# A change to a kernel

A Trainium2 kernel in Tile. Each change is traced through the code before it is run; then its result is given, and at the end why.

## The inputs

From the reference program:

~~~python
D_MODEL = 1024
BATCH = 1
SEQ = 1024
DEPTH = 1
CHUNK = 64
D_SHORT = D_MODEL
D_CONF = D_MODEL
SHORT_K = 3
CONF_K = 31
D_FF = -(-8 * D_MODEL // (3 * 256)) * 256
N_MOD = 6
EPS = 1e-6
LN_EPS = 1e-5
SPLITS = (D_SHORT, 2 * D_SHORT, 3 * D_SHORT,
          3 * D_SHORT + D_CONF, 3 * D_SHORT + 2 * D_CONF,
          3 * D_SHORT + 2 * D_CONF + D_MODEL)
D_IN = 3 * D_SHORT + 2 * D_CONF + 2 * D_MODEL
kernel_name = 'hybrid_shortconv_conformer_gated_block'
_drawn_inputs = setup_inputs
def setup_inputs(seed: int = 0) -> dict:
    key = jax.random.key(seed)
    ks = jax.random.split(key, 20)
    n = jax.random.normal
    d = D_MODEL
    return {
        'x': n(ks[0], (BATCH, SEQ, d), jnp.float32),
        'c': n(ks[1], (BATCH, d), jnp.float32),
        'w_ada': n(ks[2], (DEPTH, d, N_MOD * d), jnp.float32) * (0.5 * d ** -0.5),
        'b_ada': n(ks[3], (DEPTH, N_MOD * d), jnp.float32) * 0.02,
        'norm_mix_g': 1.0 + 0.05 * n(ks[4], (DEPTH, d), jnp.float32),
        'w_in': n(ks[5], (DEPTH, d, D_IN), jnp.float32) * d ** -0.5,
        'conv_short_w': n(ks[6], (DEPTH, SHORT_K, D_SHORT), jnp.float32) * SHORT_K ** -0.5,
        'w_short_out': n(ks[7], (DEPTH, D_SHORT, d), jnp.float32) * D_SHORT ** -0.5,
        'conv_conf_w': n(ks[8], (DEPTH, CONF_K, D_CONF), jnp.float32) * CONF_K ** -0.5,
        'conv_conf_b': n(ks[9], (DEPTH, D_CONF), jnp.float32) * 0.02,
        'conf_ln_g': 1.0 + 0.05 * n(ks[10], (DEPTH, D_CONF), jnp.float32),
        'conf_ln_b': n(ks[11], (DEPTH, D_CONF), jnp.float32) * 0.02,
        'w_conf_out': n(ks[12], (DEPTH, D_CONF, d), jnp.float32) * D_CONF ** -0.5,
        'w_o': n(ks[13], (DEPTH, d, d), jnp.float32) * d ** -0.5,
        'norm_ffn_g': 1.0 + 0.05 * n(ks[14], (DEPTH, d), jnp.float32),
        'w_ffn_in': n(ks[15], (DEPTH, d, 2 * D_FF), jnp.float32) * d ** -0.5,
        'w_ffn_out': n(ks[16], (DEPTH, D_FF, d), jnp.float32) * D_FF ** -0.5,
        'final_norm_g': 1.0 + 0.05 * n(ks[17], (d,), jnp.float32),
    }
def setup_inputs(seed=0):
    import zlib
    import numpy as np
    out = dict(_drawn_inputs(seed))
    spreads = {}
    factors = {'norm_mix_g': 3.012,
     'conv_conf_b': 25.169,
     'conf_ln_g': 46.514,
     'conf_ln_b': 64.0,
     'norm_ffn_g': 4.231}
    for name, (base, spread) in spreads.items():
        noise = np.random.default_rng([zlib.crc32(name.encode()), seed]).standard_normal(out[name].shape)
        drawn = base * np.exp(spread * noise) if base else spread * noise
        out[name] = __import__('jax').numpy.asarray(drawn.astype(out[name].dtype))
    for name, factor in factors.items():
        out[name] = (out[name] * factor).astype(out[name].dtype)
    return out
~~~

## The kernel

This version passes the check below.

~~~python
from contextlib import ExitStack
import numpy as np
import concourse.bass as bass
import concourse.tile as tile
from concourse import mybir
from concourse._compat import with_exitstack
F32 = mybir.dt.float32
F32R = mybir.dt.float32r
AF = mybir.ActivationFunctionType
ALU = mybir.AluOpType
P = 128
D = 1024
T = 1024
H = 512
KC = D // P
DFF = 2816
FC = DFF // P
SK = 3
CK = 31
EPS = 1e-6
LN_EPS = 1e-5
V_GMIX, V_GFFN, V_GFIN, V_LNG, V_LNB, V_CB = (8 * i for i in range(6))
V_SW = 48
V_CW = V_SW + SK * KC
V_ADA = V_CW + CK * KC
NV = V_ADA + 48
ADA_ORDER = [b for k in range(KC) for b in (8 + k, k)] + list(range(16, 48))
LEAD = 7
X1_AT = 2
AHEAD = 2
PAIRS = [
    ("p", 0), ("g", ("b", 2), ("b", 3)), ("p", 1), ("u", 3), ("q", 0), ("g", ("b", 4), ("b", 5)), ("p", 2), ("u", 4),
    ("p", 3), ("g", ("b", 6), ("b", 7)), ("q", 2), ("u", 5), ("p", 4), ("g", ("a", 0), ("a", 1)), ("p", 5), ("u", 6),
    ("q", 4), ("p", 6), ("p", 7), ("u", 7), ("q", 6), ("g", ("a", 2), ("a", 3)),
    ("g", ("a", 4), ("a", 5)), ("g", ("a", 6), ("a", 7)),
]
CONV_READS = 66
NORM_AT = 2
LAG = 2
POOL_LAST = (0, 3, 5)
PRODUCTS = "1265734"
GROUP, GROUPS = 3, 3
REST = 2 * GROUP * GROUPS
PIECES = [(0, 512), (512, 256), (768, 256)]
FILL = 264
@with_exitstack
def block_kernel(ctx: ExitStack, tc: tile.TileContext, xT, c, vecs, ada, w_first, w_plain, w_duals,
                 w_short, w_conf, w_o, w_fi, w_fo, w_last, outT):
    nc = tc.nc
    def pool(name, bufs, **kw):
        return ctx.enter_context(tc.tile_pool(name=name, bufs=bufs, **kw))
    def open_pool(name, bufs, stack=None, **kw):
        p = tc.tile_pool(name=name, bufs=bufs, reuse_waits="tile", **kw)
        return p, (stack.enter_context(p) if stack else p.__enter__())
    def close(*pools):
        for p, _ in reversed(pools):
            p.__exit__(None, None, None)
    cp = pool("const", 1)
    fill = pool("fill", 1)
    tp = pool("t", 58)
    rawp = pool("raw", 3)
    whp = pool("wh", 3)
    wlp = pool("wl", 3)
    psp = pool("ps", 6, space=bass.MemoryType.PSUM)
    ps2p = pool("ps2", 2, space=bass.MemoryType.PSUM)
    dram = pool("scratch", 1, space=bass.MemoryType.DRAM)
    gsp = pool("gs", 6)
    phase_1 = [open_pool("uc", 8), open_pool("diff", 1)]
    ucp, diffp = (p for _, p in phase_1)
    rawbp = pool("raw_b", 2, side="right")
    def ps_tile(name):
        return psp.tile([P, H], F32, tag="ps", name=name)
    def ps2_tile(name):
        return ps2p.tile([P, H], F32, tag="ps2", name=name)
    def hl_tile(name, dt=F32R):
        return tp.tile([P, H], dt, tag="t", name=name)
    def s_tile(name, dt=F32):
        return hl_tile(name, dt)
    def g_tile(name):
        return gsp.tile([P, H], F32, tag="gs", name=name)
    def f32(t):
        return t.bitcast(F32)
    halves = (slice(0, H), slice(H, T))
    nc.gpsimd.memset(fill.tile([P, FILL], F32, name="fill"), 0.0)
    vec = cp.tile([P, NV], F32, name="vec")
    cs = cp.tile([P, D], F32, name="cs")
    ones = cp.tile([P, P], F32, name="ones")
    nc.vector.memset(ones, 1.0)
    eps1 = cp.tile([P, 1], F32, name="eps1")
    nc.vector.memset(eps1, EPS)
    eps2 = cp.tile([P, 1], F32, name="eps2")
    nc.vector.memset(eps2, LN_EPS)
    mod = cp.tile([P, 48], F32, name="mod")
    aff1 = cp.tile([P, KC], F32, name="aff1")
    aff2 = cp.tile([P, KC], F32, name="aff2")
    wsum = cp.tile([P, CK // 2 * KC], F32, name="wsum")
    def col(base, k):
        return vec[:, base + k : base + k + 1]
    def modc(i):
        return mod[:, i : i + 1]
    raws = [rawp] * 3 + [rawbp] * 2
    def raw_tile(n=1024):
        raws.append(raws.pop(0))
        return raws[-1].tile([P, 1024], F32, tag="raw", name="raw")[:, :n]
    def load(src, n=1024):
        raw = raw_tile(n)
        nc.sync.dma_start(raw, src)
        return raw
    def weights(src, n=1024, after=(), lo_engine=nc.vector):
        return split_w(load(src, n), n, after, lo_engine)
    def split_w(raw, n, after=(), lo_engine=nc.vector):
        wh = whp.tile([P, 1024], F32R, tag="wh", name="wh")[:, :n]
        wl = wlp.tile([P, 1024], F32R, tag="wl", name="wl")[:, :n]
        with ExitStack() as order:
            for ins in after:
                order.enter_context(tc.issue_after(ins))
            nc.scalar.copy(wh, raw)
            lo_engine.tensor_tensor(wl, raw, f32(wh), ALU.subtract)
        return wh, wl
    def dual_units(mats, n, early=False, eng=nc.vector):
        a = {}
        def get(*blocks):
            for b in blocks:
                a[b] = load(mats[("11", "12", "21", "22").index(b)], n)
        def unit(m):
            if early:
                get(*{"1": ("11",), "2": ("12",), "6": ("21", "22", "11"), "3": ("12",), "4": ("22",)}.get(m, ()))
            elif m == "1":
                get("11", "12", "21", "22")
            if m in "12":
                return split_w(a["1" + m], n, (), eng)
            if m == "6":
                a["s1"] = a["22"] if early else raw_tile(n)
                eng.tensor_tensor(a["s1"], a["21"], a["22"], ALU.add)
                eng.tensor_tensor(a["21"], a["21"], a["11"], ALU.add)
                eng.tensor_tensor(a["11"], a["11"], a["s1"], ALU.add)
            elif m == "3":
                eng.tensor_tensor(a["12"], a["12"], a["11"], ALU.add)
            return split_w(a[{"6": "11", "5": "s1", "7": "21", "3": "12", "4": "22"}[m]], n, (), eng)
        return {m: (lambda m=m: unit(m)) for m in PRODUCTS}
    plan = [(w_first[k], LEAD * P) for k in range(KC)]
    plan += [(w_plain[0], 1024)]
    for d in range(len(PAIRS) // 2):
        units = dual_units([w_duals[d, m] for m in range(4)], 1024, eng=nc.gpsimd)
        plan += [units[m] for m in PRODUCTS]
    plan += [(w_short[k], 1024, (), nc.gpsimd) for k in range(KC)]
    plan += [(w[k], 1024) for w in (w_conf, w_o) for _ in range(2) for k in range(KC)]
    ready = []
    def next_w(ahead=AHEAD):
        fetch(ahead + 1)
        return ready.pop(0)
    def fetch(n):
        while plan and len(ready) < n:
            unit = plan.pop(0)
            ready.append(unit() if callable(unit) else weights(*unit))
    def modulation(i, raw=None):
        b = ADA_ORDER[i]
        if raw is None:
            raw = load(ada[i])
        else:
            nc.sync.dma_start(raw, ada[i])
        nc.vector.tensor_tensor_reduce(
            out=raw, in0=raw, in1=cs, scale=1.0, scalar=col(V_ADA, b),
            op0=ALU.mult, op1=ALU.add, accum_out=modc(b),
        )
    def affine(dst, k, sc, g):
        nc.vector.scalar_tensor_tensor(
            out=dst[:, k : k + 1], in0=modc(sc + k), scalar=1.0, in1=col(g, k),
            op0=ALU.add, op1=ALU.mult,
        )
    def mm3(outs, wsl, w, xs, first, last, again=False):
        wh, wl = w[0][:, wsl], w[1][:, wsl]
        for ps, (xh, xl) in zip(outs, xs):
            nc.tensor.matmul(ps, wh, xh, start=first, stop=False, skip_group_check=again)
            nc.tensor.matmul(ps, wh, xl, start=False, stop=False, skip_group_check=again)
        for ps, (xh, _) in zip(outs, xs):
            mm3.ins = nc.tensor.matmul(ps, wl, xh, start=False, stop=last, skip_group_check=again).ins
    def col_block(w, act, hs, name):
        outs = [ps_tile(f"{name}{h}") for h in hs]
        for k in range(KC):
            mm3(outs, slice(k * P, k * P + P), w, [act[k][h] for h in hs], k == 0, k == KC - 1)
        return outs
    def product(banks, m, t, evac=None, between=None, y_tile=ps2_tile):
        w = next_w()
        b = {"1": "x", "6": "x", "7": "x", "4": "x", "2": "y", "5": "z", "3": "z"}[m]
        n = len(t)
        for p in range(2):
            if m in "125":
                banks[b, p] = (y_tile if b == "y" else ps_tile)(b)
            ps = banks[b, p]
            for k in range(n):
                c0 = (p * n + k) * P
                mm3([ps], slice(c0, c0 + P), w, [t[k]], m in "125" and k == 0, k == n - 1, m in "6734")
            if evac:
                evac(p, m, ps)
            if between and p == 0:
                between()
    def split(src, tile_of, name):
        hi, lo = tile_of(name + "h", dt=F32R), tile_of(name + "l", dt=F32R)
        nc.scalar.copy(hi, src)
        split.ins = nc.vector.tensor_tensor(lo, src, f32(hi), ALU.subtract).ins
        return hi, lo
    def t_pair(name):
        return hl_tile(name + "h"), hl_tile(name + "l")
    def t_split(src, hi, lo):
        nc.scalar.copy(hi, src)
        nc.vector.tensor_tensor(lo, src, f32(hi), ALU.subtract)
    def minus(out, a, b):
        nc.vector.scalar_tensor_tensor(out=out, in0=a, scalar=-1.0, in1=b, op0=ALU.mult, op1=ALU.subtract)
    def rstd_start(ss, eps, name, n=H, tile_of=g_tile):
        r, t = tile_of(name + "r")[:, :n], tile_of(name + "t")[:, :n]
        ss = ss[:, :n]
        nc.scalar.activation(t, ss, AF.Ln, bias=eps)
        exp = nc.scalar.activation(r, t, AF.Exp, scale=-0.5)
        return ss, eps, r, t, exp.ins
    def rstd_end(ss, eps, r, t, exp):
        nc.vector.scalar_tensor_tensor(out=t, in0=r, scalar=-0.5, in1=r, op0=ALU.mult, op1=ALU.mult)
        nc.vector.scalar_tensor_tensor(out=t, in0=ss, scalar=eps, in1=t, op0=ALU.add, op1=ALU.mult)
        nc.vector.scalar_tensor_tensor(out=r, in0=t, scalar=1.5, in1=r, op0=ALU.add, op1=ALU.mult)
        return r
    def rstd(*args):
        return rstd_end(*rstd_start(*args))
    def load_ln(ins):
        with tc.issue_after(ins):
            nc.scalar.activation(cp.tile([P, 1], F32, name="ln"), ones[:, :1], AF.Ln)
    def modulate(src, r, scale, shift, name):
        begin = nc.vector.scalar_tensor_tensor(out=src, in0=src, scalar=scale, in1=r, op0=ALU.mult, op1=ALU.mult)
        hi, lo = hl_tile(name + "h"), hl_tile(name + "l")
        act = nc.scalar.activation(hi, src, AF.Identity, bias=shift)
        last = nc.vector.scalar_tensor_tensor(
            out=lo, in0=src, scalar=shift, in1=f32(hi), op0=ALU.add, op1=ALU.subtract
        )
        nc.scalar.activation(src, src, AF.Identity, bias=shift)
        modulate.ins = begin.ins, act.ins, last.ins
        return hi, lo
    def first_operands(act, n=2):
        return [(next_w(), act(k)) for k in range(n)]
    def row_blocks(act, n, name, ops=(), unit=lambda k: next_w()):
        outs = [(ps_tile if o < 6 else ps2_tile)(f"{name}{o}") for o in range(n)]
        ops = list(ops)
        for k in range(KC):
            if k == len(ops):
                xs = act(k)
                ops.append((unit(k), xs))
            if k == KC - 2:
                continue
            for o in range(n):
                for kk in range(KC - 2, KC) if k == KC - 1 else (k,):
                    w, xs = ops[kk]
                    mm3([outs[o]], slice(o * P, o * P + P), w, [xs], kk == 0, kk == KC - 1)
        return outs
    x = {}
    def squares_x(h):
        for k in range(KC):
            x[k, h] = s_tile(f"x{k}{h}")
            nc.sync.dma_start(x[k, h], xT[k, :, halves[h]])
            sq = g_tile("sq")
            nc.scalar.activation(sq, x[k, h], AF.Square, scale=1.0 / 32.0)
            if k == 0:
                acc = sq
            else:
                eng = nc.gpsimd if h else nc.vector
                eng.tensor_tensor(acc, acc, sq, ALU.add)
        return acc
    def norm_start(acc, name, n=H, tile_of=g_tile, ss_tile=ps_tile):
        ss = ss_tile("ss")
        nc.tensor.matmul(ss[:, :n], ones, acc, start=True, stop=True)
        return rstd_start(ss, eps1, name, n, tile_of)
    u = []
    gate_dram = {(b, j): dram.tile([P, T], F32, name=f"gate_{b}{j}") for b in "ab" for j in range(KC)}
    def uc_tile(name, n=T + CK - 1, dt=F32):
        return ucp.tile([P, T + CK - 1], dt, tag="uc", name=name)[:, :n]
    def u_tile(j):
        t = uc_tile(f"u{j}")
        nc.gpsimd.memset(t[:, : CK - 1], 0.0)
        return t
    def glu(j, h, gl, vc):
        if h == 0:
            u.append(u_tile(j))
        sig = g_tile("sig")
        nc.scalar.activation(sig, gl, AF.Sigmoid)
        nc.vector.tensor_tensor(u[j][:, CK - 1 + h * H : CK - 1 + (h + 1) * H], vc, sig, ALU.mult)
    def gate(b, j, h, ps):
        sig = g_tile("sig")
        nc.scalar.activation(sig, ps, AF.Sigmoid)
        nc.scalar.dma_start(gate_dram[b, j][:, halves[h]], sig)
    hT = [[None, None] for _ in range(KC)]
    rx_0 = rstd_end(*norm_start(squares_x(0), "rx0"))
    nc.sync.dma_start(cs, c.to_broadcast([P, D]))
    nc.sync.dma_start(vec, vecs)
    silu = nc.scalar.activation(cs, cs, AF.Silu)
    load_ln(silu.ins)
    def lead_w(k):
        return weights(w_first[k], LEAD * P, modulate.ins[:1], nc.gpsimd if k > X1_AT + 2 else nc.vector)
    def act_x(k, h):
        nonlocal rx_1
        if h == 0:
            with ExitStack() as after:
                if k:
                    after.enter_context(tc.issue_after(modulate.ins[0]))
                for i in range(2 * k, 2 * k + 2):
                    modulation(i, ucp.tile([P, T + CK - 1], F32, tag="uc", name="ada")[:, :D])
            affine(aff1, k, 8, V_GMIX)
        hT[k][h] = modulate(x[k, h], rx_1 if h else rx_0, aff1[:, k : k + 1], modc(k), f"h{k}{h}")
        if h == 0:
            if k == X1_AT:
                rx_1 = squares_x(1)
            elif k == X1_AT + 2:
                with tc.issue_after(mm3.ins), tc.issue_after(modulate.ins[1]):
                    rx_1 = norm_start(rx_1, "rx1", ss_tile=ps2_tile)
            elif k == X1_AT + 3:
                with tc.issue_after(modulate.ins[2]):
                    rx_1 = rstd_end(*rx_1)
        return hT[k][h]
    rx_1 = None
    for h in range(2):
        lead = row_blocks(lambda k: act_x(k, h), LEAD, "lead", **({} if h else {"unit": lead_w}))
        for j in range(LEAD // 2):
            glu(j, h, lead[2 * j], lead[2 * j + 1])
        gate("b", 0, h, lead[-1])
    KH = KC // 2
    th = {m: [None] * KH for m in PRODUCTS}
    t2 = []
    for k in range(KH):
        (b11, b12), (b21, b22) = ((x[i, 0], x[i, 1]) for i in (k, k + KH))
        th["1"][k], th["2"][k], th["3"][k] = hT[k][0], hT[k + KH][0], hT[k + KH][1]
        nc.vector.tensor_tensor(b11, b11, b12, ALU.subtract)
        t2 = hl_tile("t2", dt=F32)
        minus(t2, b11, b22)
        th["6"][k] = t_pair("t2")
        t_split(t2, *th["6"][k])
        minus(b21, t2, b21)
        nc.vector.tensor_tensor(b12, b22, b12, ALU.subtract)
    for h, ps in enumerate(col_block(next_w(), hT, (0, 1), "gb")):
        gate("b", 1, h, ps)
    for m, i, h in (("5", 0, 0), ("7", 0, 1), ("4", KH, 0)):
        for k in range(KH):
            th[m][k] = t_pair("t")
            t_split(x[k + i, h], *th[m][k])
    sc = [None] * KC
    q_dram = {}
    def q_store(j):
        for h in range(2):
            s = uc_tile("qs", T, F32R)
            nc.scalar.copy(s[:, :H], sc[j][:, halves[h]])
            nc.gpsimd.tensor_tensor(s[:, H:], sc[j][:, halves[h]], f32(s[:, :H]), ALU.subtract)
            q_dram[j, h] = dram.tile([P, T], F32, name=f"q{j}{h}")
            nc.sync.dma_start(q_dram[j, h], f32(s))
    def short_conv(j, p):
        sc[j] = uc_tile(f"sc{j}", T)
        nc.scalar.activation(sc[j], p[:, :T], AF.Copy, scale=col(V_SW, j))
        for s in range(1, SK):
            nc.vector.scalar_tensor_tensor(
                out=sc[j], in0=p[:, s : s + T], scalar=col(V_SW + s * KC, j), in1=sc[j], op0=ALU.mult, op1=ALU.add
            )
    reads = []
    def plus(out, ps, b):
        reads.append(nc.vector.tensor_tensor(out, ps, b, ALU.add).ins)
    def minus_times(out, a, b):
        nc.vector.scalar_tensor_tensor(out=out, in0=a, scalar=-1.0, in1=b, op0=ALU.mult, op1=ALU.mult)
    def win_evac(pairs):
        st = [{} for _ in pairs]
        def start(e, kind, j):
            if kind == "u":
                u.append(u_tile(j))
                e["b"] = [u[j][:, CK - 1 + h * H : CK - 1 + (h + 1) * H] for h in range(2)]
            elif kind == "p":
                e["p"] = uc_tile(f"p{j}", T + SK - 1)
                nc.gpsimd.memset(e["p"][:, : SK - 1], 0.0)
                e["b"] = [e["p"][:, SK - 1 + h * H : SK - 1 + (h + 1) * H] for h in range(2)]
            elif kind == "g":
                e["t"] = [uc_tile("sig", T) for _ in range(2)]
                e["b"], e["c"] = ([t[:, s] for s in halves] for t in e["t"])
        def evac(i, m, ps):
            kind, j, *rest = pairs[i]
            e = st[i]
            if m == "1":
                start(e, kind, j)
                if kind == "q":
                    e["b"] = [g_tile("m")]
            if m == "6" and kind == "q":
                e["b"].append(g_tile("v"))
            if m in "16":
                nc.scalar.copy(e["b"][m == "6"], ps)
            elif m in "23":
                h = m == "3"
                b = e["b"][h]
                plus(b, ps, b)
                if kind == "u" and h:
                    nc.vector.tensor_tensor(b, b, e["z"], ALU.mult)
                elif kind == "p" and h:
                    minus_times(b, e["z"], b)
                elif kind == "q":
                    nc.vector.tensor_tensor(sc[j][:, halves[h]], b, sc[j][:, halves[h]], ALU.mult)
                elif kind == "g":
                    nc.scalar.activation(b, b, AF.Sigmoid)
            elif m == "5":
                e["z"] = e["c"][1] if kind == "g" else g_tile("z")
                nc.scalar.copy(e["z"], ps)
            elif m == "7":
                plus(e["z"], ps, e["z"])
                if kind in "ug":
                    nc.scalar.activation(e["z"], e["z"], AF.Sigmoid, scale=-1.0)
                elif kind == "q":
                    minus_times(sc[j + 1][:, halves[1]], e["z"], sc[j + 1][:, halves[1]])
            else:
                if kind in "ug":
                    sig = e["c"][0] if kind == "g" else g_tile("sig")
                    nc.scalar.activation(sig, ps, AF.Sigmoid, scale=-1.0)
                if kind == "u":
                    nc.vector.tensor_tensor(e["b"][0], e["b"][0], sig, ALU.mult)
                elif kind == "p":
                    minus_times(e["b"][0], ps, e["b"][0])
                    short_conv(j, e["p"])
                elif kind == "q":
                    minus_times(sc[j + 1][:, halves[0]], ps, sc[j + 1][:, halves[0]])
                    for i in range(2):
                        q_store(j + i)
                else:
                    for g, t in zip((j, *rest), e["t"]):
                        nc.scalar.dma_start(gate_dram[g], t)
        return evac
    qT = [[None, None] for _ in range(KC)]
    def q_load(j, h):
        qT[j][h] = t_pair(f"q{j}{h}")
        for t, s in zip(qT[j][h], halves):
            nc.sync.dma_start(f32(t), q_dram[j, h][:, s])
    taps = vec[:, V_CW : V_CW + CK // 2 * 2 * KC].rearrange("p (j two k) -> p j two k", two=2, k=KC)
    nc.vector.tensor_tensor(wsum.rearrange("p (j k) -> p j k", k=KC), taps[:, :, 0], taps[:, :, 1], ALU.add)
    cv_dram = [dram.tile([P, T], F32, name=f"cv{j}") for j in range(KC)]
    NE = (T + CK - 1) // 2
    TAPS = CK // 2 * 3 + 2
    def conv(j):
        eo = u[j].rearrange("p (n two) -> p n two", two=2)
        ev, od = eo[:, :, 0], eo[:, :, 1]
        diff = diffp.tile([P, T + CK - 1], F32, tag="diff", name="diff")
        d, e = diff[:, :NE], diff[:, NE : 2 * NE - 1]
        with tc.issue_after(reads[j * CONV_READS // KC]):
            nc.vector.tensor_tensor(d, ev, od, ALU.subtract)
            nc.vector.tensor_tensor(e, ev[:, 1:], od[:, : NE - 1], ALU.subtract)
        a0, a1 = ps2_tile("c0"), ps2_tile("c1")
        n = 0
        def tap(out, src, s, wt, acc):
            nonlocal n
            n += 1
            with tc.issue_after(reads[(j * TAPS + n) * CONV_READS // (KC * TAPS)]):
                nc.vector.scalar_tensor_tensor(
                    out=out, in0=src[:, s : s + H], scalar=wt, in1=acc, op0=ALU.mult, op1=ALU.add
                )
        nc.scalar.activation(a0, od[:, :H], AF.Copy, scale=wsum[:, j : j + 1])
        for s in range(1, CK // 2 + 1):
            last = s == CK // 2
            tap(a0, od, s, col(V_CW + 2 * s * KC, j) if last else wsum[:, s * KC + j : s * KC + j + 1], a0)
        for s in range(CK // 2):
            tap(a1, e, s, col(V_CW + (2 * s + 1) * KC, j), a1 if s else a0)
        for s in range(CK // 2 + 1):
            tap(a0, d, s, col(V_CW + 2 * s * KC, j), a0)
        for i, a in enumerate((a0, a1)):
            nc.scalar.activation(eo[:, : H, i], a, AF.Identity, bias=col(V_CB, j))
        nc.scalar.dma_start(cv_dram[j], u[j][:, :T])
    cv = []
    def ln_mean():
        tot = diffp.tile([P, T + CK - 1], F32, tag="diff", name="tot")[:, :T]
        for j in range(KC):
            cv.append(uc_tile(f"cv{j}", T))
            nc.sync.dma_start(cv[j], cv_dram[j])
            if j:
                nc.vector.tensor_tensor(tot, tot if j > 1 else cv[0], cv[j], ALU.add)
        nc.vector.tensor_scalar(tot, tot, 1.0 / D, None, ALU.mult)
        for h in range(2):
            mps = ps_tile("mu")
            nc.tensor.matmul(mps, ones, tot[:, halves[h]], start=True, stop=True)
            nc.scalar.copy(tot[:, halves[h]], mps)
        return tot
    def ln_squares():
        sqs = [None, None]
        for j in range(KC):
            nc.vector.tensor_tensor(cv[j], cv[j], mu, ALU.subtract)
            for h in range(2):
                sq = g_tile("sq")
                nc.scalar.activation(sq, cv[j][:, halves[h]], AF.Square, scale=1.0 / 32.0)
                if j == 0:
                    sqs[h] = sq
                else:
                    nc.vector.tensor_tensor(sqs[h], sqs[h], sq, ALU.add)
        return sqs
    def ln_rstd(sqs):
        rl = []
        for h in range(2):
            vps = ps_tile("var")
            nc.tensor.matmul(vps, ones, sqs[h], start=True, stop=True)
            rl.append(rstd(vps, eps2, f"rl{h}"))
        return rl
    n_duals = len(PAIRS) // 2
    for d in range(n_duals):
        banks, evac = {}, win_evac(PAIRS[2 * d : 2 * d + 2])
        for i, m in enumerate(PRODUCTS):
            product(banks, m, th[m], evac, y_tile=ps_tile)
            if d == n_duals - 1:
                for n in range(4 * i, min(4 * i + 4, 2 * KC)):
                    q_load(n // 2, n % 2)
    for j in range(KC):
        conv(j)
    ma = {}
    for j in range(KC):
        for h, ps in enumerate(col_block(next_w(), qT, (0, 1), "ya")):
            ga = g_tile("ga")
            nc.gpsimd.dma_start(ga, gate_dram["a", j][:, halves[h]])
            ma[j, h] = s_tile(f"ma{j}{h}")
            nc.vector.tensor_tensor(ma[j, h], ps, ga, ALU.mult)
        if j == 1:
            mu = ln_mean()
            sqs = ln_squares()
        if j == 6:
            rl = ln_rstd(sqs)
        modulation(16 + j)
    def act_b(k, h):
        z = cv[k][:, halves[h]]
        nc.vector.tensor_tensor(z, z, rl[h], ALU.mult)
        nc.scalar.activation(z, z, AF.Silu, bias=col(V_LNB, k), scale=col(V_LNG, k))
        modulation(24 + KC * h + k)
        return split(z, s_tile, "zs")
    mg = [[None, None] for _ in range(KC)]
    def join(o, h, g):
        nc.vector.tensor_tensor(g, g, ma[o, h], ALU.add)
        mg[o][h] = split(g, hl_tile, f"mg{o}{h}")
    ops = ()
    for h in range(2):
        yb = row_blocks(lambda k: act_b(k, h), KC, "yb", ops)
        if h == 0:
            ops = first_operands(lambda k: act_b(k, 1))
        gs = []
        for o in range(KC):
            g = g_tile("gb")
            nc.gpsimd.dma_start(g, gate_dram["b", o][:, halves[h]])
            nc.vector.tensor_tensor(g, yb[o], g, ALU.mult)
            gs.append(g)
            if o >= 4:
                join(o - 4, h, gs[o - 4])
        for o in range(KC - 4, KC):
            join(o, h, gs[o])
    x1 = [None] * KC
    x1_dram = [dram.tile([P, T], F32, name=f"x1_dram{j}") for j in range(KC)]
    def mix(j, h):
        xr = g_tile("xr")
        nc.gpsimd.dma_start(xr, xT[j, :, halves[h]])
        (o,) = col_block(next_w(), mg, (h,), "mix")
        if h == 0:
            x1[j] = ucp.tile([P, T + CK - 1], F32, tag="uc", name=f"x1{j}")[:, :T]
        dst = x1[j][:, halves[h]]
        nc.vector.scalar_tensor_tensor(out=dst, in0=o, scalar=modc(16 + j), in1=xr, op0=ALU.mult, op1=ALU.add)
        nc.gpsimd.dma_start(x1_dram[j][:, halves[h]], dst)
        sq = nc.scalar.activation(xr, dst, AF.Square, scale=1.0 / 32.0)
        if j == KC - 1:
            load_ln(sq.ins)
        if j == 0:
            sums[h] = xr
        else:
            nc.vector.tensor_tensor(sums[h], sums[h], xr, ALU.add)
    def h2_of(k, h, r2, hi_lo=None):
        t = x1[k][:, halves[h]]
        nc.vector.scalar_tensor_tensor(out=t, in0=t, scalar=aff2[:, k : k + 1], in1=r2, op0=ALU.mult, op1=ALU.mult)
        if hi_lo:
            hi, lo = hi_lo
            nc.scalar.activation(hi, t, AF.Identity, bias=modc(24 + k))
            nc.vector.scalar_tensor_tensor(
                out=lo, in0=t, scalar=modc(24 + k), in1=f32(hi), op0=ALU.add, op1=ALU.subtract
            )
        nc.scalar.activation(t, t, AF.Identity, bias=modc(24 + k))
        return t
    ts = {m: [None] * (KC // 2) for m in PRODUCTS}
    def norm_2_first():
        r2 = rstd_end(*norm_start(sums[0], "r2"))
        for k in range(KC):
            ts["12"[k // KH]][k % KH] = hl = t_pair(f"h2{k}")
            h2_of(k, 0, r2, hl)
    def norm_2_last(r2):
        r2 = rstd_end(*r2)
        t2 = []
        for k in range(KH):
            h2_of(k, 1, r2)
            b22 = h2_of(k + KH, 1, r2)
            b11, b12 = (x1[k][:, s] for s in halves)
            nc.vector.tensor_tensor(b11, b11, b12, ALU.subtract)
            t2.append(hl_tile("t2", dt=F32))
            minus(t2[k], b11, b22)
            ts["6"][k] = t_pair("t2")
            t_split(t2[k], *ts["6"][k])
        for k in range(KH):
            ts["5"][k] = t_pair("t1")
            t_split(x1[k][:, halves[0]], *ts["5"][k])
        for k in range(KH):
            b12, b22 = x1[k][:, halves[1]], x1[k + KH][:, halves[1]]
            nc.vector.tensor_tensor(b12, b22, b12, ALU.subtract)
            ts["7"][k] = t_pair("t3")
            t_split(b12, *ts["7"][k])
        for k in range(KH):
            ts["3"][k] = t_pair("b22")
            t_split(x1[k + KH][:, halves[1]], *ts["3"][k])
        b21 = [x1[k + KH][:, halves[0]] for k in range(KH)]
        for k in range(KH):
            minus(b21[k], t2[k], b21[k])
        for k in range(KH):
            ts["4"][k] = t_pair("t4")
            t_split(b21[k], *ts["4"][k])
    sums = {}
    for h in range(2):
        for j in range(KC):
            mix(j, h)
            if h == 1 and j == 0:
                for k in range(KC):
                    affine(aff2, k, 32, V_GFFN)
                norm_2_first()
    N_IN = FC // 2
    in_units = [dual_units([w_fi[d, m] for m in range(4)], 1024, d < 2) for d in range(N_IN)]
    in_order = [(d, m) for d in range(2) for m in "12"] + [(d, m) for d in range(2) for m in PRODUCTS[2:]]
    in_order += [(d, m) for d in range(2, N_IN) for m in PRODUCTS]
    plan += [in_units[d][m] for d, m in in_order]
    ha = {}
    in_banks = [{} for _ in range(N_IN)]
    def in_tile(d, m):
        if m == "1" or (m == "6" if d == 0 else m == "5" and d > 1):
            return g_tile("g" + m)
        return hl_tile("g" + m, dt=F32) if d == 0 else gip.tile([P, H], F32, tag="g", name="g" + m)
    def in_evac(d):
        def evac(p, m, ps):
            f = 2 * d + p
            if m in "165":
                ha[f, m] = t = in_tile(d, m)
                nc.scalar.copy(t, ps)
            elif m == "2":
                nc.vector.tensor_tensor(ha[f, "1"], ps, ha[f, "1"], ALU.add)
            elif m == "7":
                t = ha[f, "5"]
                nc.vector.tensor_tensor(t, ps, t, ALU.add)
                nc.scalar.activation(t, t, AF.Silu, scale=-1.0)
            elif m == "3":
                t = ha[f, "6"]
                nc.vector.tensor_tensor(t, ps, t, ALU.add)
                nc.vector.tensor_tensor(t, t, ha[f, "5"], ALU.mult)
            else:
                t = gip.tile([P, H], F32, tag="g", name="g4")
                nc.scalar.activation(t, ps, AF.Silu, scale=-1.0)
                nc.vector.tensor_tensor(t, t, ha[f, "1"], ALU.mult)
                ha[f, "4"] = t
        return evac
    hid_dram = {}
    def store(key, src):
        s = stagep.tile([P, T], F32R, tag="stage", name="stage")
        t_split(src, s[:, :H], s[:, H:])
        hid_dram[key] = dram.tile([P, T], F32R, name="hid" + "_".join(map(str, key)))
        nc.gpsimd.dma_start(hid_dram[key], s)
    def hid_set(d):
        (b11, b12), (b21, b22) = ((ha[2 * d + p, "4"], ha[2 * d + p, "6"]) for p in range(2))
        if 2 * d >= REST:
            for p, half in enumerate(((b11, b12), (b21, b22))):
                for h in range(2):
                    store((2 * d + p, h), half[h])
            return
        store((d, "1"), b11)
        store((d, "2"), b21)
        t2 = gip.tile([P, H], F32, tag="g", name="t2")
        nc.vector.tensor_tensor(b11, b11, b12, ALU.subtract)
        minus(t2, b11, b22)
        store((d, "6"), t2)
        store((d, "5"), b11)
        nc.vector.tensor_tensor(b12, b22, b12, ALU.subtract)
        store((d, "7"), b12)
        store((d, "3"), b22)
        minus(b21, t2, b21)
        store((d, "4"), b21)
    def t_load(key):
        hl = t_pair("t")
        for t, s in zip(hl, halves):
            nc.gpsimd.dma_start(t, hid_dram[key][:, s])
        return hl
    to = {}
    def group_load(g, m):
        to[g, m] = [t_load((g * GROUP + i, m)) for i in range(GROUP)]
    def in_product(d, m):
        product(in_banks[d], m, ts[m], in_evac(d), y_tile=ps_tile if d == 1 else ps2_tile)
        if d == N_IN - 1:
            group_load(0, m)
    def norm_2_start():
        nonlocal r2
        r2 = norm_start(sums[1], "r2")
    r2 = None
    product(in_banks[0], "1", ts["1"], in_evac(0), norm_2_start)
    for d, m in in_order[1:4]:
        in_product(d, m)
    norm_2_last(r2)
    close(*phase_1)
    raws.append(open_pool("raw_a", 1, side="right", stack=ctx)[1])
    x1ap = open_pool("x1a", 2, side="right", stack=ctx)[1]
    phase_2 = [open_pool("gi", 7), open_pool("stage", 3, side="right")]
    gip, stagep = (p for _, p in phase_2)
    for d, m in in_order[4:]:
        in_product(d, m)
        if m == PRODUCTS[-1]:
            if 2 <= d < 6:
                for i in range(40 + 2 * (d - 2), 42 + 2 * (d - 2)):
                    modulation(i, x1ap.tile([P, T], F32, tag="x1", name="ada"))
            hid_set(d)
    ng2 = cp.tile([P, KC], F32, name="ng2")
    nc.vector.tensor_scalar(ng2, mod[:, 40:48], -1.0, None, ALU.mult)
    x1 = [x1ap.tile([P, T], F32, tag="x1", name=f"x1{j}") for j in range(2)]
    for j in range(2):
        nc.gpsimd.dma_start(x1[j], x1_dram[j])
    close(*phase_2)
    x1bp = open_pool("x1b", 6, stack=ctx)[1]
    x1 += [x1bp.tile([P, T], F32, tag="x1", name=f"x1{j}") for j in range(2, KC)]
    for j in (4, 5, 2, 3, 6, 7):
        nc.gpsimd.dma_start(x1[j], x1_dram[j])
    def out_evac(d):
        def evac(p, m, ps):
            low = m in "574"
            j = 2 * d + p + 4 * low
            dst = x1[j][:, halves[m in "6537"]]
            nc.vector.scalar_tensor_tensor(
                out=dst, in0=ps, scalar=ng2[:, j : j + 1] if low else modc(40 + j), in1=dst, op0=ALU.mult, op1=ALU.add
            )
        return evac
    hid = {}
    n = 2 * GROUP * P
    for g in range(GROUPS):
        for d in range(2):
            units = dual_units([w_fo[g, d, m] for m in range(4)], n)
            plan += [units[m] for m in PRODUCTS]
    for g in range(GROUPS):
        for d in range(2):
            banks = {}
            for m in PRODUCTS:
                product(banks, m, to[g, m], out_evac(d))
                if d == 0 and m == "1":
                    if g < GROUPS - 1:
                        for q in PRODUCTS:
                            group_load(g + 1, q)
                    else:
                        for h in range(2):
                            for f in range(REST, FC):
                                hid[f, h] = t_load((f, h))
    ws = {}
    for f in range(REST, FC, 2):
        for oh in range(2):
            raw = load(w_last[(f - REST) // 2, oh])
            for d in range(2):
                ws[f + d, oh] = t_pair("lw")
                t_split(raw[:, d * H : (d + 1) * H], *ws[f + d, oh])
    LAST = len(PIECES) - 1
    def wide_tile(name):
        return hl_tile(name, dt=F32)
    def on_pool(i, j):
        return i < LAST or j in POOL_LAST
    def piece_out(i, j):
        at, n = PIECES[i]
        h, off = at // H, at % H
        o = ps_tile("y")[:, :n]
        for f in range(REST, FC):
            xs = tuple(t[:, off : off + n] for t in hid[f, h])
            c0 = (j % 4) * P
            mm3([o], slice(c0, c0 + P), ws[f, j // 4], [xs], f == REST, f == FC - 1)
        dst = x1[j][:, at : at + n]
        evac = nc.vector.scalar_tensor_tensor(out=dst, in0=o, scalar=modc(40 + j), in1=dst, op0=ALU.mult, op1=ALU.add)
        piece_out.ins = evac.ins
        sq = wide_tile("sq")[:, :n]
        act = nc.scalar.activation(sq, dst, AF.Square, scale=1.0 / 32.0)
        if i == LAST and j == KC - 1:
            load_ln(act.ins)
        if on_pool(i, j):
            nc.scalar.activation(dst, dst, AF.Copy, scale=col(V_GFIN, j))
        sqs.append(sq)
    def piece_sum(i, j):
        with tc.issue_after(piece_out.ins):
            nc.vector.tensor_tensor(sqs[0], sqs[0], sqs[j], ALU.add)
    def piece_scale(i, rf):
        at, n = PIECES[i]
        m = H // n
        for j in range(0, KC, m):
            ys = wide_tile("y") if m > 1 else x1[j][:, at : at + n]
            ys = ys.rearrange("p (m n) -> p m n", n=n)
            for d in range(m):
                y, src = ys[:, d], x1[j + d][:, at : at + n]
                if on_pool(i, j + d):
                    nc.gpsimd.tensor_tensor(y, src, rf, ALU.mult)
                else:
                    nc.vector.scalar_tensor_tensor(
                        out=y, in0=src, scalar=col(V_GFIN, j + d), in1=rf, op0=ALU.mult, op1=ALU.mult
                    )
            nc.sync.dma_start(outT[j : j + m, :, at : at + n].rearrange("m p n -> p m n"), ys)
    def piece_norm(i, acc):
        return norm_start(acc, "rf", PIECES[i][1], wide_tile)
    for i in range(len(PIECES)):
        acc, sqs = sqs[0] if i else None, []
        lag = LAG if i == LAST else 0
        for j in range(KC):
            piece_out(i, j)
            if j > lag:
                piece_sum(i, j - lag)
            if i and j == NORM_AT:
                norm = piece_norm(i - 1, acc)
            if i and j == NORM_AT + 3:
                with tc.issue_after(piece_out.ins):
                    rf = rstd_end(*norm)
                piece_scale(i - 1, rf)
        for j in range(KC - lag, KC):
            piece_sum(i, j)
    piece_scale(LAST, rstd_end(*piece_norm(LAST, sqs[0])))
def _chunks(v):
    return v.reshape(-1, P).T
def _cols(w, blocks):
    w = w.reshape(KC, P, -1, P).transpose(2, 1, 0, 3)
    return np.ascontiguousarray(w[blocks]).reshape(len(blocks), P, KC * P)
def _duals(w, rows, ks):
    w = w.reshape(w.shape[0] // P, P, -1, P)
    n = len(rows[0]) // 2
    return np.stack([
        w[list(k)][:, :, list(r)].reshape(len(k), P, n, 2, P).transpose(2, 1, 3, 0, 4).reshape(n, P, -1)
        for r in rows for k in ks
    ], axis=1)
def kernel(**inputs):
    import concourse.bacc as bacc
    from concourse.bass_utils import run_bass_kernel_spmd
    i = {k: np.asarray(v) for k, v in inputs.items()}
    x = i["x"].reshape(T, D)
    vecs = np.concatenate(
        [_chunks(i[n].reshape(-1)) for n in ("norm_mix_g", "norm_ffn_g", "final_norm_g", "conf_ln_g", "conf_ln_b",
                                             "conv_conf_b", "conv_short_w", "conv_conf_w", "b_ada")],
        axis=1,
    )
    w_in = i["w_in"][0]
    j = list(range(KC))
    bs, cc, vs, vc, gl, ga, gb = ([8 * n + m for m in j] for n in range(7))
    n = LEAD // 2
    lead = [b for m in j[:n] for b in (gl[m], vc[m])] + gb[:1]
    at = {"u": lambda m: (vc[m], gl[m]), "p": lambda m: (cc[m], vs[m]), "q": lambda m: (bs[m], bs[m + 1]),
          "g": lambda *gs: [(ga if b == "a" else gb)[m] for b, m in gs]}
    pairs = [at[kind](*a) for kind, *a in PAIRS]
    w_fi, w_fo = i["w_ffn_in"][0], i["w_ffn_out"][0]
    arrays = {
        "xT": x.T.reshape(KC, P, T),
        "c": i["c"],
        "vecs": vecs,
        "ada": i["w_ada"][0].reshape(D, 48, P).transpose(1, 2, 0)[ADA_ORDER],
        "w_first": w_in.reshape(KC, P, -1, P)[:, :, lead].reshape(KC, P, LEAD * P),
        "w_plain": _cols(w_in, gb[1:2]),
        "w_duals": _duals(w_in, list(zip(*pairs)), [range(KC // 2), range(KC // 2, KC)]),
        "w_short": _cols(i["w_short_out"][0], j),
        "w_conf": i["w_conf_out"][0].reshape(KC, P, D),
        "w_o": _cols(i["w_o"][0], j),
        "w_fi": _duals(w_fi, [[FC + f for f in range(FC)], list(range(FC))], [range(KC // 2), range(KC // 2, KC)]),
        "w_fo": np.stack([_duals(w_fo, [range(4), range(4, 8)], [range(f, f + 2 * GROUP, 2), range(f + 1, f + 2 * GROUP, 2)])
                          for f in range(0, REST, 2 * GROUP)]),
        "w_last": w_fo[REST * P :].reshape(-1, 2, P, 2, H).transpose(0, 3, 2, 1, 4).reshape(-1, 2, P, 1024),
    }
    nc = bacc.Bacc("TRN2", target_bir_lowering=False, num_devices=1, dynamic_dma_scratch_size=4096)
    feeds, args = {}, []
    for name, a in arrays.items():
        feeds[f"in_{name}"] = np.ascontiguousarray(a)
        args.append(nc.dram_tensor(f"in_{name}", a.shape, F32, kind="ExternalInput").ap())
    args.append(nc.dram_tensor("outT", (KC, P, T), F32, kind="ExternalOutput").ap())
    with tile.TileContext(nc) as tc:
        block_kernel(tc, *args)
    r = run_bass_kernel_spmd(nc, [feeds], core_ids=[0])
    out = r.results[0]["outT"]
    return np.ascontiguousarray(out.reshape(D, T).T).reshape(1, T, D)
~~~

## The check

Each version is built for the chip and then run in the instruction-level simulator with its race detector on. The run must end, and the outputs must be finite and agree with the reference within bounds. A version can fail by a data race, a semaphore race, a deadlock, NaN or inf, wrong values, a read of memory that it has not written, or a refusal by the build. The simulator fills memory that was never written with NaN and refuses most reads of bytes that still belong to an earlier tile. Tile gives a tile its slot at its first write; tiles of one tag take their slots in the order in which the code first writes them, while other ready work may be reordered; a deadlock over slots is found when the kernel is built.

## Change 1, to the kernel above

~~~diff
--- before.py
+++ after.py
@@ -366,7 +366,7 @@
                 e["b"] = [u[j][:, CK - 1 + h * H : CK - 1 + (h + 1) * H] for h in range(2)]
             elif kind == "p":
                 e["p"] = uc_tile(f"p{j}", T + SK - 1)
-                nc.gpsimd.memset(e["p"][:, : SK - 1], 0.0)
+                nc.vector.memset(e["p"][:, : SK - 1], 0.0)
                 e["b"] = [e["p"][:, SK - 1 + h * H : SK - 1 + (h + 1) * H] for h in range(2)]
             elif kind == "g":
                 e["t"] = [uc_tile("sig", T) for _ in range(2)]
@@ -458,25 +458,27 @@
         for i, a in enumerate((a0, a1)):
             nc.scalar.activation(eo[:, : H, i], a, AF.Identity, bias=col(V_CB, j))
         nc.scalar.dma_start(cv_dram[j], u[j][:, :T])
+        for h in range(2):
+            nc.vector.tensor_tensor(tot[h], tot[h], u[j][:, halves[h]], ALU.add)
     cv = []
+    tot = [hl_tile(f"tot{h}", dt=F32) for h in range(2)]
+    for t in tot:
+        nc.gpsimd.memset(t, 0.0)
     def ln_mean():
-        tot = diffp.tile([P, T + CK - 1], F32, tag="diff", name="tot")[:, :T]
+        mu = []
+        for h in range(2):
+            mps = ps_tile("mu")
+            nc.tensor.matmul(mps, ones, tot[h], start=True, stop=True)
+            nc.scalar.activation(tot[h], mps, AF.Copy, scale=1.0 / D)
+            mu.append(tot[h])
+        return mu
+    def ln_squares():
+        sqs = [None, None]
         for j in range(KC):
             cv.append(uc_tile(f"cv{j}", T))
             nc.sync.dma_start(cv[j], cv_dram[j])
-            if j:
-                nc.vector.tensor_tensor(tot, tot if j > 1 else cv[0], cv[j], ALU.add)
-        nc.vector.tensor_scalar(tot, tot, 1.0 / D, None, ALU.mult)
-        for h in range(2):
-            mps = ps_tile("mu")
-            nc.tensor.matmul(mps, ones, tot[:, halves[h]], start=True, stop=True)
-            nc.scalar.copy(tot[:, halves[h]], mps)
-        return tot
-    def ln_squares():
-        sqs = [None, None]
-        for j in range(KC):
-            nc.vector.tensor_tensor(cv[j], cv[j], mu, ALU.subtract)
             for h in range(2):
+                nc.vector.tensor_tensor(cv[j][:, halves[h]], cv[j][:, halves[h]], mu[h], ALU.subtract)
                 sq = g_tile("sq")
                 nc.scalar.activation(sq, cv[j][:, halves[h]], AF.Square, scale=1.0 / 32.0)
                 if j == 0:
@@ -508,18 +510,19 @@
             nc.gpsimd.dma_start(ga, gate_dram["a", j][:, halves[h]])
             ma[j, h] = s_tile(f"ma{j}{h}")
             nc.vector.tensor_tensor(ma[j, h], ps, ga, ALU.mult)
-        if j == 1:
+        if j == 0:
             mu = ln_mean()
             sqs = ln_squares()
-        if j == 6:
+        if j == 5:
             rl = ln_rstd(sqs)
         modulation(16 + j)
     def act_b(k, h):
         z = cv[k][:, halves[h]]
         nc.vector.tensor_tensor(z, z, rl[h], ALU.mult)
         nc.scalar.activation(z, z, AF.Silu, bias=col(V_LNB, k), scale=col(V_LNG, k))
+        hl = split(z, s_tile, "zs")
         modulation(24 + KC * h + k)
-        return split(z, s_tile, "zs")
+        return hl
     mg = [[None, None] for _ in range(KC)]
     def join(o, h, g):
         nc.vector.tensor_tensor(g, g, ma[o, h], ALU.add)
~~~

### Trace

1. The hunks, in order.
- H1: the memset of the `SK - 1` = 2 pad columns of each `p{j}` tile (tag "uc") moves from GpSimd to VectorE.
- H2a: `conv(j)` gains two VectorE adds, `tot[h] += u[j][:, halves[h]]`.
- H2b: `tot` becomes two [128, 512] F32 tiles of tag "t" (pool `tp`, 58 slots), zeroed by GpSimd, in place of one tile of tag "diff".
- H2c: `ln_mean` is now a matmul into a "ps" bank and a scaled ScalarE copy into `tot[h]`. The `cv` loads (tag "uc") move to `ln_squares`, and the subtraction goes by halves.
- H3: `ln_mean` and `ln_squares` move from j = 1 to j = 0, and `ln_rstd` from j = 6 to j = 5 (tags "gs", "ps", "uc").
- H4: in `act_b`, `split` now comes before `modulation`.

2. H1. VectorE writes `e["p"][:, :2]`, F32 in SBUF, which is legal. The memset is still the tile's first write, and `short_conv` reads it later under a tracked dependency. Can it block the VectorE queue while it waits for a "uc" slot?
- "uc" has 8 slots. After the lead u0..u2 are live, but `conv` is traced after all duals and pinned behind `reads[j * 66 // 8]`.
- There are 12 duals with 6 `plus` calls each, so 72 reads. `conv(0)` spans reads 0..8 and `conv(7)` spans 57..66.
- The scheduler can therefore place each conv among the duals, and its store, with the two new adds, frees u[j].
- The memset gets its slot when scheduled, and the `plus` on the same tile already runs on VectorE after it. The move adds no new edge of that kind.

3. H2a, values.
- `conv` writes `eo[:, :H, i]` for i = 0, 1, which covers `u[j]` columns 0..1023. These are the bytes stored to `cv_dram[j]`.
- The new adds read columns 0..511 and 512..1023 after those writes, so `tot[h]` ends as the sum over j = 0..7 of cv[j].
- Both inputs start at partition 0 in SBUF. The DMA only reads `u[j]`, so read meets read.
- `tot` is defined after `def conv` but before `for j in range(KC): conv(j)`, and the memsets are traced before the adds. The name resolves and the first read finds zeros.

4. H2c, values.
- `ones` is all 1.0, so the matmul sums partitions into every row. `scale=1.0 / D` gives the mean over 8 × 128 = 1024 channels.
- ScalarE reads PSUM and writes SBUF, which is legal. Its write to `tot[h]` depends on `mps`, which the matmul that reads `tot[h]` produces.
- `mu[h]` is [128, 512] against `cv[j][:, halves[h]]` [128, 512], so the shapes match.

5. H2b, the slots of tag "t". Tiles of one tag are first written in code order, so the position of the two memsets matters. The "t" first writes in code order are:
- 16 x tiles and 32 hT tiles;
- per k, one `t2` and a pair for "6" (4 + 8);
- pairs for "5", "7" and "4" (24);
- then `tot0`, `tot1`, whose memsets are traced before the dual loop;
- then 32 qT tiles in the last dual, then 16 `ma`.

6. Live "t" tiles during the duals.
- `th` holds 7 products × 4 × 2 = 56 tiles. "1", "2" and "3" are `hT[k][0]`, `hT[k + KH][0]` and `hT[k + KH][1]` (24 tiles); the other 32 are new pairs.
- `hT[k][1]` for k < 4 dies after the "gb" `col_block`.
- Each x tile and `t2` dies after its split, except as follows. `x[k + KH, 1]` (b22) is last read in `b12 = b22 - b12`, and `x[k + KH, 0]` is last read by the "4" split.
- All of these releases need nothing later in the program.
- With `tot`, 56 + 2 = 58, equal to `pool("t", 58)`. The last "4" pair is written at about 56 + 1 live, its source x dies, and then both memsets find a slot. It fits with none spare.

7. The last dual, d = 11, now with no spare slot. `q_load` takes 8 tiles after product i = 0..3.
- After "1", the 8 tiles of `th["1"]` are released, and q n = 0..3 take those 8.
- After "2", "6" and "5" the same happens: 8 freed, 8 taken, always 58.
- After "7", "3" and "4", 24 are freed, leaving 32 qT + 2 tot = 34.

Does a release wait on a q load? The loads sit on the sync queue, which also carries the weight loads. `next_w` fetches two units ahead, and product "1" needs only weights traced before q n = 0. Each later group waits only on a product traced before it. The passing code had 2 spare slots against 8 needed, so at least 6 of these waits existed already. No cycle appears.

8. Later "t" pressure.
- In the "ya" loop the count is 32 qT + 2 tot + 16 ma = 50 at most.
- `tot` dies after the last subtraction in `ln_squares`, whose inputs are `cv_dram` and `mu`.
- From `act_b` on the count equals the old one.

9. "uc" and the new adds. u[j] is now released only after two more VectorE adds, which need the `tot` memsets. Those wait on the "4" splits, which precede dual 0 and depend on no "uc" slot. Adds for j depend on adds for j − 1, the order in which the convs already run through the single "diff" slot and the two "ps2" banks. At `ln_squares` the eight cv tiles take all 8 slots. cv0 needs a released u, sc, qs or sig tile, and none of those releases waits on "ya".

10. H3, "gs" (6 slots).
- At j = 0, `ga` is taken twice and freed by the multiplies. `sqs[0]` and `sqs[1]` are then held, and the other squares rotate through 4 slots.
- At j = 5, `rstd` for h = 0 takes r and t: `sqs[1]` + r + t, with `sqs[0]` freed by its matmul.
- h = 1 adds r and t, at most 5 live. Afterwards `rl[0]` and `rl[1]` stay, and `ga` for j = 6, 7 has 4 slots.

"ps": `mu` and `var` each take one of 6 banks beside 2 "ya" banks, with `start=True, stop=True`. `ln_mean` needs all eight convs' adds, which are traced earlier.

11. H4. `split` reads z and writes two "t" tiles. `modulation(24 + KC * h + k)` uses a raw slot and writes `modc(b)`, which is read only later, in `affine(aff2, ...)` and `h2_of`. The two share no bytes, so the swap changes order only. The removed block in `ln_mean` took away a "diff" tile and adds that read `cv`, and the load-to-subtract dependency on `cv[j]` remains.

12. Weighing. No fault is certain and the values match the old mean up to rounding. The riskiest new access is the pair of `tot` tiles in tag "t". They bring the live count to exactly 58, and a deadlock at build would follow if one more tile were held. `tp = pool("t", 58)` closes it, together with each `q_load` group following the product whose 8 tiles it reuses. A slot deadlock from the altered schedule remains the possible fault. The forecast is a pass.

Verdict before the run: it passes the check (chance of passing: 77 in 100).

### Result

The version passed the check.

## Why change 1 passed

A near version deadlocked:

~~~text
DeadlockException: Deadlock detected!
Tile q01h_3826 (needed by I-3828, InstDMACopy from kernel.py::427) is waiting for a slot of tag 't' of pool 't' (bufs=58); all of that tag's slots are held by h00h_191, h00l_192, h10h_231, h10l_232, h20h_271, h20l_272, h30h_350, h30l_351, h40h_390, h40l_391, h41h_721, h41l_722, h50h_436, h50l_437, h51h_754, h51l_755, h60h_479, h60l_480, h61h_787, h61l_788, h70h_498, h70l_499, h71h_799, h71l_800, q00h_3822, q00l_3823, t2h_873, t2h_882, t2h_891, t2h_900, t2l_874, t2l_883, t2l_892, t2l_901, th_1002, th_1006, th_1010, th_966, th_970, th_974, th_978, th_982, th_986, th_990, th_994, th_998, tl_1003, [cut]
[cut]
~~~

From that version to this one:

~~~diff
--- before.py
+++ after.py
@@ -367,5 +367,5 @@
             elif kind == "p":
                 e["p"] = uc_tile(f"p{j}", T + SK - 1)
-                nc.gpsimd.memset(e["p"][:, : SK - 1], 0.0)
+                nc.vector.memset(e["p"][:, : SK - 1], 0.0)
                 e["b"] = [e["p"][:, SK - 1 + h * H : SK - 1 + (h + 1) * H] for h in range(2)]
             elif kind == "g":
@@ -460,10 +460,9 @@
         nc.scalar.dma_start(cv_dram[j], u[j][:, :T])
         for h in range(2):
-            if j == 0:
-                nc.scalar.copy(tot[h], u[j][:, halves[h]])
-            else:
-                nc.vector.tensor_tensor(tot[h], tot[h], u[j][:, halves[h]], ALU.add)
+            nc.vector.tensor_tensor(tot[h], tot[h], u[j][:, halves[h]], ALU.add)
     cv = []
     tot = [hl_tile(f"tot{h}", dt=F32) for h in range(2)]
+    for t in tot:
+        nc.gpsimd.memset(t, 0.0)
     def ln_mean():
         mu = []
~~~

The weakest place is tag "t". `tp = pool("t", 58)` holds the 56 `th` tiles (7 × 4 × 2) until dual 11, so two slots are spare. The deciding rule is the check's statement on Tile: a tile gets its slot at its first write, and tiles of one tag are first written in code order.

`nc.gpsimd.memset(t, 0.0)` stands before the dual loop, so both `tot` tiles take the spare slots ahead of every `q_load`.

In the near version the first write was `nc.scalar.copy(tot[h], u[j][:, halves[h]])` in `conv(0)`, traced after all 32 `q_load` tiles. The message names 24 `h` tiles, 8 `t2`, 12 `th` and `q00h_3822`, `q00l_3823`; with 12 `tl` (cut after `tl_1003`) that makes 58. `q00` took the spare pair, and `q01h_3826` (I-3828) waits for a `th` release in dual 11.

The message is cut before the rest of the cycle, which likely runs through "uc". `tot` queues behind `q01h`, and every `u[j]` is held until its write into `tot`. Then u0..u7 alone would claim all 8 "uc" slots, while dual 11 needs four `sig` tiles. The unchanged kernel is safe because `u[j]` is freed by its store to `cv_dram[j]`, which needs no "t" slot. The chip: not run.

The trace in hindsight. Steps 5, 6 and 9 decided it: the memsets precede the `q_load` tiles, 56 + 2 = 58 fits, and the release of `u[j]` needs, besides its store, only those memsets and the adds.

Step 2 is false in "`conv(7)` spans 57..66". There are 15 + 15 + 16 = 46 taps, so the last index is (329 + 46) × 66 // 376 = 65.

Step 6 is false in "`t2` dies after its split". `minus(b21, t2, b21)` reads it afterwards; the count of 58 stands.

Step 9 is false in "depend on no "uc" slot". The x tiles were scaled with `aff1` and shifted with `modc(k)`, which `modulation` computes from `ada` tiles of tag "uc". Those tiles are freed before the splits and wait on nothing later, so the argument stands.

The result settles step 12's doubt about a slot deadlock: none arises at build. Step 12 credited the pool size and the order of the `q_load` groups; the near version has both and deadlocks, so they do not suffice without the early memsets.

To carry over. When a change adds a long-lived tile to a nearly full pool tag, find where the code first writes it among the tag's other tiles. Then check that no tile written earlier in that order waits, through another pool, on work that needs the new tile.
